# Output projection by seven block products: where the remaining sums over the merged activation are formed, and on which engine

A Trainium2 kernel in Tile, reviewed for correctness before it was run.

## The reference

~~~python
import math
import jax
import jax.numpy as jnp
from jax import lax
import numpy as np
D_MODEL = 1024
BATCH = 1
SEQ = 512
DEPTH = 1
SSM_WIDTH = 512
SSM_GROUP = 16
SSM_GROUPS = SSM_WIDTH // SSM_GROUP
SSM_STATE = 64
NSA_HEADS = 8
NSA_KV_HEADS = 2
NSA_REP = NSA_HEADS // NSA_KV_HEADS
HEAD_DIM = 64
NSA_WIDTH = NSA_HEADS * HEAD_DIM
KV_WIDTH = NSA_KV_HEADS * HEAD_DIM
CMP_BLOCK = 32
CMP_STRIDE = 16
CMP_HIDDEN = 128
SEL_BLOCK = 64
N_SELECT = 16
WINDOW = 512
Q_BLOCK = 128
N_BRANCH = 2
D_FF = 2816
CONV_WIDTH = 3
PLE_DIM = 256
EPS = 1e-6
NEG = -1e30
FORCE_BONUS = 100.0
OFF_SSM = 0
OFF_Q = OFF_SSM + SSM_WIDTH
OFF_KV = OFF_Q + NSA_WIDTH
OFF_NSA_GATE = OFF_KV + 6 * KV_WIDTH
OFF_MERGE = OFF_NSA_GATE + 3 * NSA_HEADS
IN_WIDTH = OFF_MERGE + N_BRANCH * D_MODEL
kernel_name = 'hybrid_s5_nsa_convffn_ple'
def rmsnorm(x, g):
    xf = x.astype(jnp.float32)
    y = xf * lax.rsqrt(jnp.mean(xf * xf, axis=-1, keepdims=True) + EPS)
    return (y * g.astype(jnp.float32)).astype(x.dtype)
def s5_mixer(u, a_re, a_im, log_dt, b_re, b_im, c_re, c_im, d_skip, w_glu):
    f32 = jnp.float32
    bsz, t, _ = u.shape
    uf = u.astype(f32)
    ug = uf.reshape(bsz, t, SSM_GROUPS, SSM_GROUP)
    lam = lax.complex(jnp.minimum(a_re.astype(f32), -1e-4), a_im.astype(f32))
    dt = jnp.exp(log_dt.astype(f32))[:, None]
    a_bar = jnp.exp(lam * dt)
    b_bar = lax.complex(b_re.astype(f32), b_im.astype(f32)) * ((a_bar - 1.0) / lam)[:, :, None]
    bu = lax.complex(jnp.einsum('btgc,gpc->btgp', ug, jnp.real(b_bar)),
                     jnp.einsum('btgc,gpc->btgp', ug, jnp.imag(b_bar)))
    a_seq = jnp.broadcast_to(a_bar, bu.shape)
    def combine(left, right):
        a_l, b_l = left
        a_r, b_r = right
        return a_r * a_l, a_r * b_l + b_r
    _, states = lax.associative_scan(combine, (a_seq, bu), axis=1)
    y = (jnp.einsum('gcp,btgp->btgc', c_re.astype(f32), jnp.real(states))
         - jnp.einsum('gcp,btgp->btgc', c_im.astype(f32), jnp.imag(states)))
    y = y.reshape(bsz, t, SSM_WIDTH) + d_skip.astype(f32) * uf
    y = jax.nn.gelu(y)
    y = y * jax.nn.sigmoid(y @ w_glu.astype(f32))
    return y.astype(u.dtype)
def compress_blocks(k, pe, w1, w2):
    bsz, g, t, dh = k.shape
    ch = k.reshape(bsz, g, t // CMP_STRIDE, CMP_STRIDE, dh)
    blocks = jnp.concatenate([ch[:, :, :-1], ch[:, :, 1:]], axis=3) + pe
    flat = blocks.reshape(bsz, g, blocks.shape[2], CMP_BLOCK * dh)
    return jax.nn.gelu(flat @ w1) @ w2
def nsa_mixer(q, kv, gate_logits, pe_k, pe_v, wk1, wk2, wv1, wv2):
    f32 = jnp.float32
    bsz, t, _ = q.shape
    G, R, dh = NSA_KV_HEADS, NSA_REP, HEAD_DIM
    nb = t // Q_BLOCK
    n_cmp = t // CMP_STRIDE - 1
    n_slc = t // SEL_BLOCK
    n_sel = min(N_SELECT, n_slc)
    qh = (q * (dh ** -0.5)).reshape(bsz, t, G, R, dh).transpose(0, 2, 3, 1, 4)
    kvh = kv.reshape(bsz, t, 6, G, dh).transpose(2, 0, 3, 1, 4)
    k_cmp, v_cmp, k_sel, v_sel, k_win, v_win = kvh[0], kvh[1], kvh[2], kvh[3], kvh[4], kvh[5]
    pos = jnp.arange(t)
    kc = compress_blocks(k_cmp, pe_k, wk1, wk2)
    vc = compress_blocks(v_cmp, pe_v, wv1, wv2)
    cmp_end = jnp.arange(n_cmp) * CMP_STRIDE + CMP_BLOCK - 1
    cmask = cmp_end[None, :] <= pos[:, None]
    s = jnp.einsum('bgrtd,bgnd->bgrtn', qh, kc).astype(f32)
    p_cmp = jnp.where(cmask, jax.nn.softmax(jnp.where(cmask, s, NEG), axis=-1), 0.0)
    o_cmp = jnp.einsum('bgrtn,bgnd->bgrtd', p_cmp.astype(vc.dtype), vc)
    starts = np.arange(n_cmp) * CMP_STRIDE
    sel_starts = np.arange(n_slc) * SEL_BLOCK
    overlap = jnp.asarray(((starts[:, None] < sel_starts[None, :] + SEL_BLOCK)
                           & (starts[:, None] + CMP_BLOCK > sel_starts[None, :])).astype(np.float32))
    imp = jnp.einsum('bgrtn,nj->bgtj', p_cmp, overlap)
    cur = pos // SEL_BLOCK
    blk = jnp.arange(n_slc)
    valid = blk[None, :] <= cur[:, None]
    forced = (blk[None, :] == 0) | (blk[None, :] == cur[:, None]) | (blk[None, :] == cur[:, None] - 1)
    score = jnp.where(valid, imp, -1.0) + jnp.where(forced, FORCE_BONUS, 0.0)
    _, sel_idx = lax.top_k(score, n_sel)
    n_keys = n_sel * SEL_BLOCK
    bi = jnp.arange(bsz)[:, None, None]
    gi = jnp.arange(G)[None, :, None]
    offs = jnp.arange(SEL_BLOCK)
    def sel_block(args):
        qb, ib, tb = args
        tok = (ib[..., None] * SEL_BLOCK + offs).reshape(bsz, G, Q_BLOCK * n_keys)
        kg = k_sel[bi, gi, tok].reshape(bsz, G, Q_BLOCK, n_keys, dh)
        vg = v_sel[bi, gi, tok].reshape(bsz, G, Q_BLOCK, n_keys, dh)
        m = tok.reshape(bsz, G, Q_BLOCK, n_keys) <= tb[None, None, :, None]
        sb = jnp.einsum('bgrqd,bgqkd->bgrqk', qb, kg).astype(f32)
        pb = jax.nn.softmax(jnp.where(m[:, :, None], sb, NEG), axis=-1)
        return jnp.einsum('bgrqk,bgqkd->bgrqd', pb.astype(vg.dtype), vg)
    q_blocks = qh.reshape(bsz, G, R, nb, Q_BLOCK, dh).transpose(3, 0, 1, 2, 4, 5)
    i_blocks = sel_idx.reshape(bsz, G, nb, Q_BLOCK, n_sel).transpose(2, 0, 1, 3, 4)
    t_blocks = pos.reshape(nb, Q_BLOCK)
    o_sel = lax.map(sel_block, (q_blocks, i_blocks, t_blocks))
    o_sel = o_sel.transpose(1, 2, 3, 0, 4, 5).reshape(bsz, G, R, t, dh)
    nw = WINDOW // Q_BLOCK
    def band(z):
        zb = jnp.pad(z.reshape(bsz, G, nb, Q_BLOCK, dh), ((0, 0), (0, 0), (nw, 0), (0, 0), (0, 0)))
        return jnp.concatenate([zb[:, :, j:j + nb] for j in range(nw + 1)], axis=3)
    kw = band(k_win)
    vw = band(v_win)
    kpos = ((jnp.arange(nb)[:, None] - nw) * Q_BLOCK + jnp.arange((nw + 1) * Q_BLOCK)[None, :])[:, None, :]
    qpos = t_blocks[:, :, None]
    wmask = (kpos >= 0) & (kpos <= qpos) & (qpos - kpos < WINDOW)
    qw = qh.reshape(bsz, G, R, nb, Q_BLOCK, dh)
    sw = jnp.einsum('bgrnqd,bgnkd->bgrnqk', qw, kw).astype(f32)
    pw = jax.nn.softmax(jnp.where(wmask, sw, NEG), axis=-1)
    o_win = jnp.einsum('bgrnqk,bgnkd->bgrnqd', pw.astype(vw.dtype), vw).reshape(bsz, G, R, t, dh)
    gates = jax.nn.sigmoid(gate_logits.astype(f32)).reshape(bsz, t, 3, G, R).transpose(2, 0, 3, 4, 1)[..., None]
    o = gates[0] * o_cmp + gates[1] * o_sel + gates[2] * o_win
    return o.transpose(0, 3, 1, 2, 4).reshape(bsz, t, NSA_WIDTH).astype(q.dtype)
def conv_ffn(x, w_up, conv_w, conv_b, w_down):
    hid = x @ w_up
    hid = lax.conv_general_dilated(hid, conv_w[:, None, :], window_strides=(1,),
                                   padding=[(CONV_WIDTH - 1, 0)],
                                   dimension_numbers=('NWC', 'WIO', 'NWC'),
                                   feature_group_count=hid.shape[-1]) + conv_b
    a, b = jnp.split(hid, 2, axis=-1)
    return (jax.nn.gelu(a) * b) @ w_down
def setup_inputs(seed: int = 0) -> dict:
    key = jax.random.key(seed)
    ks = jax.random.split(key, 40)
    f32 = jnp.float32
    L = DEPTH
    G, P, C = SSM_GROUPS, SSM_STATE, SSM_GROUP
    def nrm(k, shape, scale):
        return jax.random.normal(k, shape, f32) * scale
    return {
        'x': nrm(ks[0], (BATCH, SEQ, D_MODEL), 1.0),
        'p': nrm(ks[1], (DEPTH, BATCH, SEQ, PLE_DIM), 1.0),
        'g_mix': 1.0 + nrm(ks[2], (L, D_MODEL), 0.02),
        'w_in': nrm(ks[3], (L, D_MODEL, IN_WIDTH), D_MODEL ** -0.5),
        'ssm_a_re': -0.5 + nrm(ks[4], (L, G, P), 0.01),
        'ssm_a_im': math.pi * jnp.arange(P, dtype=f32) + nrm(ks[5], (L, G, P), 0.01),
        'ssm_log_dt': jax.random.uniform(ks[6], (L, G), f32, math.log(1e-3), math.log(1e-1)),
        'ssm_b_re': nrm(ks[7], (L, G, P, C), (2 * C) ** -0.5),
        'ssm_b_im': nrm(ks[8], (L, G, P, C), (2 * C) ** -0.5),
        'ssm_c_re': nrm(ks[9], (L, G, C, P), P ** -0.5),
        'ssm_c_im': nrm(ks[10], (L, G, C, P), P ** -0.5),
        'ssm_d': nrm(ks[11], (L, SSM_WIDTH), 1.0),
        'ssm_w_glu': nrm(ks[12], (L, SSM_WIDTH, SSM_WIDTH), SSM_WIDTH ** -0.5),
        'cmp_pe_k': nrm(ks[13], (L, CMP_BLOCK, HEAD_DIM), 0.02),
        'cmp_pe_v': nrm(ks[14], (L, CMP_BLOCK, HEAD_DIM), 0.02),
        'cmp_wk1': nrm(ks[15], (L, CMP_BLOCK * HEAD_DIM, CMP_HIDDEN), (CMP_BLOCK * HEAD_DIM) ** -0.5),
        'cmp_wk2': nrm(ks[16], (L, CMP_HIDDEN, HEAD_DIM), CMP_HIDDEN ** -0.5),
        'cmp_wv1': nrm(ks[17], (L, CMP_BLOCK * HEAD_DIM, CMP_HIDDEN), (CMP_BLOCK * HEAD_DIM) ** -0.5),
        'cmp_wv2': nrm(ks[18], (L, CMP_HIDDEN, HEAD_DIM), CMP_HIDDEN ** -0.5),
        'w_br_ssm': nrm(ks[19], (L, SSM_WIDTH, D_MODEL), SSM_WIDTH ** -0.5),
        'w_br_nsa': nrm(ks[20], (L, NSA_WIDTH, D_MODEL), NSA_WIDTH ** -0.5),
        'w_out': nrm(ks[21], (L, D_MODEL, D_MODEL), D_MODEL ** -0.5),
        'g_ffn': 1.0 + nrm(ks[22], (L, D_MODEL), 0.02),
        'w_up': nrm(ks[23], (L, D_MODEL, 2 * D_FF), D_MODEL ** -0.5),
        'conv_w': nrm(ks[24], (L, CONV_WIDTH, 2 * D_FF), CONV_WIDTH ** -0.5),
        'conv_b': nrm(ks[25], (L, 2 * D_FF), 0.01),
        'w_down': nrm(ks[26], (L, D_FF, D_MODEL), D_FF ** -0.5),
        'g_ple': 1.0 + nrm(ks[27], (L, D_MODEL), 0.02),
        'w_ple_gate': nrm(ks[28], (L, D_MODEL, D_MODEL), D_MODEL ** -0.5),
        'w_ple_proj': nrm(ks[29], (L, PLE_DIM, D_MODEL), PLE_DIM ** -0.5),
        'g_final': 1.0 + nrm(ks[30], (D_MODEL,), 0.02),
    }
def reference(x, p, g_mix, w_in, ssm_a_re, ssm_a_im, ssm_log_dt, ssm_b_re, ssm_b_im, ssm_c_re, ssm_c_im,
              ssm_d, ssm_w_glu, cmp_pe_k, cmp_pe_v, cmp_wk1, cmp_wk2, cmp_wv1, cmp_wv2, w_br_ssm, w_br_nsa,
              w_out, g_ffn, w_up, conv_w, conv_b, w_down, g_ple, w_ple_gate, w_ple_proj, g_final):
    h = x
    for i in range(DEPTH):
        n1 = rmsnorm(h, g_mix[i])
        z = n1 @ w_in[i]
        y_ssm = s5_mixer(z[..., OFF_SSM:OFF_Q], ssm_a_re[i], ssm_a_im[i], ssm_log_dt[i], ssm_b_re[i], ssm_b_im[i],
                         ssm_c_re[i], ssm_c_im[i], ssm_d[i], ssm_w_glu[i])
        y_nsa = nsa_mixer(z[..., OFF_Q:OFF_KV], z[..., OFF_KV:OFF_NSA_GATE], z[..., OFF_NSA_GATE:OFF_MERGE],
                          cmp_pe_k[i], cmp_pe_v[i], cmp_wk1[i], cmp_wk2[i], cmp_wv1[i], cmp_wv2[i])
        merge = jax.nn.sigmoid(z[..., OFF_MERGE:].astype(jnp.float32))
        mixed = merge[..., :D_MODEL] * (y_ssm @ w_br_ssm[i]) + merge[..., D_MODEL:] * (y_nsa @ w_br_nsa[i])
        h = h + mixed.astype(h.dtype) @ w_out[i]
        h = h + conv_ffn(rmsnorm(h, g_ffn[i]), w_up[i], conv_w[i], conv_b[i], w_down[i])
        gate = jax.nn.sigmoid(rmsnorm(h, g_ple[i]) @ w_ple_gate[i])
        h = h + gate * (p[i] @ w_ple_proj[i])
    return rmsnorm(h, g_final)
_drawn_inputs = setup_inputs
def setup_inputs(seed=0):
    import zlib
    import numpy as np
    out = dict(_drawn_inputs(seed))
    spreads = {}
    factors = {'g_mix': 8.0,
     'ssm_a_re': 200.0,
     'ssm_a_im': 77.128,
     'ssm_log_dt': 73.752,
     'ssm_b_re': 141.032,
     'ssm_b_im': 138.44,
     'ssm_c_re': 135.68,
     'ssm_c_im': 138.744,
     'cmp_pe_k': 8.0,
     'cmp_pe_v': 40.803,
     'g_ffn': 3.9,
     'conv_b': 7.834,
     'g_ple': 200.0,
     'g_final': 21.102}
    for name, (base, spread) in spreads.items():
        noise = np.random.default_rng([zlib.crc32(name.encode()), seed]).standard_normal(out[name].shape)
        drawn = base * np.exp(spread * noise) if base else spread * noise
        out[name] = jnp.asarray(drawn.astype(out[name].dtype))
    for name, factor in factors.items():
        out[name] = (out[name] * factor).astype(out[name].dtype)
    return out
~~~

## The kernel before

This version passed the check below.

Parts that the change does not touch are left out, as marked.

~~~python
import math
from contextlib import ExitStack
import concourse.bass as bass
import concourse.tile as tile
from concourse import mybir
from concourse._compat import with_exitstack
from concourse.masks import make_identity
F32 = mybir.dt.float32
F32R = mybir.dt.float32r
I32 = mybir.dt.int32
AF = mybir.ActivationFunctionType
ALU = mybir.AluOpType
AX = mybir.AxisListType
PSUM = bass.MemoryType.PSUM
MUL, ADD, SUB = ALU.mult, ALU.add, ALU.subtract
P = 128
T = 512
NQ = T // P
D = 1024
KD = D // P
H = 8
HD = 64
NCMP = 32
SSMW = 512
NPAIR = 16
L = 4
NCH = T // L
HC = NCH // 2
DFF = 2816
NF = DFF // P
PLE = 256
INW = 3864
OFF_Q = 512
OFF_KV = 1024
OFF_GATE = 1792
OFF_M = 1816
EPS = 1e-6
NEG = -1e30
MAGIC = 12582912.0
@with_exitstack
def hybrid_kernel(ctx: ExitStack, tc: tile.TileContext, A, out):
    nc = tc.nc
    V, G, S, PE = nc.vector, nc.gpsimd, nc.scalar, nc.tensor
# ... lines 44 to 63 left out
    def stg(o, a, s, b, op0, op1):
        k = len(o.shape) > 2
        if k not in gtmp:
            gtmp[k] = pP.tile([P, 8, NPAIR] if k else [P, NPAIR], F32, name=f"gt{k}")
# ... lines 68 to 78 left out
    def pool(name, bufs=1, side=None, space=None):
# ... lines 80 to 84 left out
        return tc.tile_pool(**kw)
# ... lines 86 to 89 left out
    BANKS = {"acc": 2, "s": 2, "t": 2, "o": 2}
    def bank(tag, name):
        return psp.tile([P, 512], F32, tag=tag, name=name, bufs=BANKS[tag])
    def slot(p, tag, shape, dt, name):
        return p.tile(shape, dt, tag=tag, name=name, bufs=1)
    pud = ctx.enter_context(pool("bounce", space=bass.MemoryType.DRAM))
    ident = cp.tile([P, P], F32, name="ident")
    make_identity(nc, ident)
    def small(tag, n=1, bufs=4):
        return cp.tile([P, n], F32, name=tag, tag=tag, bufs=bufs)
    sums = cp.tile([P, 8], F32, name="sums")
# ... lines 101 to 107 left out
    ROOT = 1 / math.sqrt(D)
    def square(junk, x, acc):
        S.activation(junk, x, AF.Square, scale=ROOT, accum_out=acc)
    def gvec(name, p):
        g = p.tile([P, D], F32, name="g_" + name)
# ... lines 113 to 141 left out
    def wraw(name, ld, row0, c0, kt, c, raw=None):
        if raw is None:
            raw = pw.tile([P, kt * c], F32, name="wr", tag="wr", bufs=3)
# ... lines 145 to 147 left out
    def wload(name, ld, row0, c0, kt, c, e=V, keep=None, raw=None):
        if raw is None:
            raw = wraw(name, ld, row0, c0, kt, c)
        if keep is None:
            hi = pw.tile([P, kt * c], F32R, name="wh", tag="wh").rearrange("p (k c) -> p k c", k=kt)
            lo = pw.tile([P, kt * c], F32R, name="wl", tag="wl").rearrange("p (k c) -> p k c", k=kt)
# ... lines 154 to 171 left out
    Uc = pS.tile([P, NPAIR, NCH], F32, name="Uc")
    COS, SIN = (pS.tile([P, 8, NPAIR], F32, name=n) for n in ("COS", "SIN"))
    PR, PI = (pS.tile([P, NPAIR, 5], F32, name=n) for n in ("PR", "PI"))
    rho4 = pS.tile([P, NPAIR], F32, name="rho4")
    dcol = pS.tile([P, 4], F32, name="dcol")
    bb = pS.tile([P, 2, NPAIR, 16], F32, name="bb")
    CT = pS.tile([P, 2, NPAIR, 16], F32, name="CT")
    tab = [pS.tile([P, NPAIR, HC], F32, name=f"tab{i}") for i in range(2)]
    ZZ = [[pS.tile([P, 4, L, 2, 16], F32, name=f"Z{i}{b}") for i in range(2)] for b in range(2)]
    CX = [[pS.tile([P, 4, 5, 2, 16], F32, name=f"CX{i}{b}") for i in range(2)] for b in range(2)]
    sP = ExitStack()
    pP = sP.enter_context(pool("ssm_prep", 1, "right"))
    braw = pP.tile([P, 2, NPAIR, 16], F32, name="braw")
    bt = pP.tile([P, NPAIR, 16], F32, name="bt")
    kr, ki = (pP.tile([P, NPAIR], F32, name=n) for n in ("kr", "ki"))
    prow = pP.tile([NPAIR, 3, P], F32, name="prow")
    dlog = pP.tile([NPAIR, 2], F32, name="dlog")
    drow = pP.tile([4, P], F32, name="drow")
    perow = pP.tile([NPAIR, 2, P], F32, name="perow")
    craw = pP.tile([P, 2, 4, 2, HD], F32, name="craw")
# ... lines 192 to 197 left out
    ones = pP.tile([P, P], F32, name="ones")
    V.memset(ones, 1.0)
    one = pP.tile([1, P], F32R, name="one")
# ... lines 201 to 205 left out
    grow2 = pP.tile([2 * KD, P], F32, name="grow2")
    gains = cp.tile([P, 2, KD], F32, name="gains")
# ... lines 208 to 210 left out
    odds = pa.tile([P, 128], F32, name="odds")
    gates = odds[:, :96].rearrange("p (q c) -> p q c", q=NQ)
    rowok, blk = odds[:, 96:97], odds[:, 100:104]
    WV = slot(pa, "kv", [P, 2, KD, 280], F32R, "WV")
# ... lines 215 to 227 left out
    VCOLS = ((OFF_KV + 384, 0, P, wv0[:, 0]),
# ... lines 229 to 262 left out
    prm = pP.tile([P, 3, NPAIR], F32, name="prm")
    def st(name, shape=(P, NPAIR), dt=F32, tag=None):
        return pP.tile(list(shape), dt, name=name, tag=tag or name)
# ... lines 266 to 298 left out
    def u_split(ct, part):
        if not part:
            uw.append([pw.tile([P, KD * P], F32R, name=n, tag=n).rearrange("p (k c) -> p k c", k=KD)
# ... lines 302 to 305 left out
    pjd = pud.tile([2, NQ, P, 512], F32, name="pjd")
    wp, eps = {}, {}
    def wp_tiles(h2):
        wp[h2] = [pw.tile([P, 2, 512], F32R, name=n, tag=n) for n in ("wh", "wl")]
# ... lines 310 to 324 left out
    def e_out(h2, qts):
        for qt in qts:
            t = stage[4 * h2 + qt]
            if t is None:
                t = pw.tile([P, 512], F32, name="pj", tag="mg")
# ... lines 330 to 398 left out
    with tc.manual_schedule(engines={mybir.EngineType.PE, mybir.EngineType.Activation, mybir.EngineType.DVE,
# ... lines 400 to 463 left out
        VV = slot(pa, "v8", [P, NQ, 2, 2, 2, HD], F32R, "VV")
# ... lines 465 to 494 left out
    ud = pud.tile([4, P, L, NCH], F32, name="ud")
    uhigh, ulow = [], []
    for ct in range(4):
# ... lines 498 to 501 left out
        un = pw.tile([P, L, NCH], F32, name="un", tag="mg")
# ... lines 503 to 548 left out
    FL = slot(pa, "ptc", [P, 2, 16, 2, NCMP], F32, "FL")
# ... lines 550 to 560 left out
    RC = [pS.tile([P, NPAIR], F32, name=f"RC{i}") for i in range(2)]
# ... lines 562 to 573 left out
    MID = HC // 2
# ... lines 575 to 588 left out
    maskb = pa.tile([P, T], F32, name="maskb")
    maskc = pa.tile([P, NQ, NCMP], F32, name="maskc")
# ... lines 591 to 615 left out
    def mt4(tag, n=NCH, bufs=1):
        return pM.tile([P, 4, n], F32, name=tag, tag=tag, bufs=bufs)
    SR = [pM.tile([P, 4, NCH + 1], F32, name=f"sr{i}") for i in range(2)]
    def ssm_quarter(q, afters):
        pq = slice(4 * q, 4 * q + 4)
        un = pM.tile([P, T], F32, name="un", tag="un")
# ... lines 622 to 626 left out
        def powers(dsts, n, m, p0, p1, b0, b1, ops, e, after):
# ... lines 628 to 630 left out
            for dst, x, y, op in zip(dsts, (c0, c1), (c1, c0), ops):
                u, v = (pM.tile([P, 4, n, 16], F32, name=f"{m}{i}", tag=f"{m}{i}") for i in range(2))
# ... lines 633 to 644 left out
        WB = []
# ... lines 646 to 660 left out
        def mh(tag):
            return pM.tile([P, 2, 4, HC], F32, name=tag, tag=tag, bufs=2)
# ... lines 663 to 679 left out
        dec = pM.tile([P, 4, HC], F32, name="dec", tag="dec")
# ... lines 681 to 684 left out
        for h in range(2):
            if h:
                c4 = [pM.tile([P, 4], F32, name=f"c4{i}", tag=f"c4{i}") for i in range(4)]
# ... lines 688 to 713 left out
    W2 = pa.tile([P, 2, HD], F32, name="W2")
    nc.sync.dma_start(W2[:, 0], dr("cmp_wk2", 0, [[HD, P], [1, HD]]))
    nc.sync.dma_start(W2[:, 1], dr("cmp_wv2", 0, [[HD, P], [1, HD]]))
    W2d = pa.tile([P, 2, HD], F32, name="W2d")
    def w2d():
        G.tensor_copy(W2d, W2[:, 0:1].to_broadcast([P, 2, HD]))
    KK = slot(pa, "kv", [P, 2, 2, T], F32R, "KK")
    KC = pa.tile([P, 2, 2, 64], F32R, name="KC")
    QT = slot(cp, "h16", [P, 4, 2, T], F32R, "QT")
# ... lines 723 to 749 left out
    def compress(i):
        hps = bank("acc", "hps")
        for c in range(2):
            if c == len(w1s[i]):
                w1s[i].append(w1load("cmp_wv1", 1, pw.tile([P, 8, P], F32, name="w1", tag="wr", bufs=3)))
# ... lines 755 to 758 left out
        h1 = pa.tile([P, 64], F32, name=f"hid{i}")
# ... lines 760 to 769 left out
        VC = slot(pa, "v4", [P, 2, 4, 2, HD], F32R, "VC")
        hid = pw.tile([P, 2, 4, NCMP], F32, name="hidv", tag="mg")
        V.tensor_copy(hid, h1.rearrange("p (g n) -> p g n", g=2)[:, :, None].to_broadcast([P, 2, 4, NCMP]))
        for g in range(2):
            PE.matmul(kps[:, 64 * g:64 * g + 64], hid[:, g].rearrange("p r n -> p (r n)"), W2[:, 1],
                      start=True, stop=True)
            vc = pw.tile([P, 4, HD], F32, name="vc", tag="mg")
# ... lines 777 to 802 left out
    VC = compress(1)
# ... lines 804 to 817 left out
    PTC = slot(pa, "ptc", [P, 2, 2, T], F32R, "PTC")
    def compressed(qt):
# ... lines 820 to 824 left out
        sc = pw.tile([P, H, NCMP], F32, name="cmps", tag="mg")
# ... lines 826 to 856 left out
    for hc in range(2):
        hi, lo = wload("ssm_w_glu", SSMW, 0, hc * 256, 4, 256, V)
        for cc in range(2):
# ... lines 860 to 864 left out
            sg, yg = (pw.tile([P, T], F32, name=n, tag="mg") for n in ("sg", "yg"))
# ... lines 866 to 872 left out
    t1s.append(slot(po, "t16", [P, 4, T], F32, "t1b"))
    sB = ExitStack()
    pt = sB.enter_context(pool("att", 2, "right"))
    class Unit:
        def __init__(self, h, br):
            self.h, self.br = h, br
            self.g, self.i, self.r0 = h // 4, h // 2, 64 * (h % 2)
            self.pr, self.ph, self.pl = {}, {}, {}
        def queries(self, prev):
            if self.br:
                self.QQ = prev.QQ
            else:
                self.QQ = pt.tile([P, 2, T], F32R, name="QQ", tag="QQ")
                for half in range(2):
                    nc.sync.dma_start(self.QQ[64 * half:64 * half + 64].bitcast(F32),
                                      QT[self.r0:self.r0 + 64, self.i].bitcast(F32))
        def scores(self, qt):
            w = P * (qt + 1)
            ps = bank("s", "sps")
            for x in range(2):
                PE.matmul(ps[:, :w], self.QQ[:, x, qt * P:(qt + 1) * P], KK[:, self.br, self.g, :w],
                          start=x == 0, stop=x == 1)
            pp = self.pr[qt] = pt.tile([P, w], F32, name=f"pr{qt}", tag=f"pr{qt}", bufs=3 if qt == NQ - 1 else 2)
            nb, su = small("nb", 1, 8), small("su", 1, 8)
            V.tensor_tensor_reduce(out=pp, in0=ps[:, :w], in1=maskb[:, T - w:], scale=-(HD ** -0.5), scalar=3e38,
                                   op0=ADD, op1=ALU.min, accum_out=nb)
            S.activation(pp, pp, AF.Exp, bias=nb, scale=-1.0, accum_out=su)
            V.reciprocal(su, su)
            c = 8 * (self.br + 1) + self.h
            ts(pp, pp, su, gates[:, qt, c:c + 1], MUL, MUL, G)
        def transposed(self, kt):
            w = T - kt * P
            ps = bank("t", "ptp")
            for qt in range(kt, NQ):
                PE.transpose(ps[:, (qt - kt) * P:(qt - kt + 1) * P],
                             self.pr[qt][:, kt * P:(kt + 1) * P], ident)
            self.ph[kt], self.pl[kt] = (pt.tile([P, T], F32R, name=n, tag=n, bufs=3)[:, :w] for n in ("ph", "pl"))
            split(self.ph[kt], self.pl[kt], ps[:, :w])
        def values(self, kt, prev):
            g = self.g
            if kt == NQ - 1:
                self.ops = prev.ops if self.br else bank("o", "ops")
                if not self.br:
                    vc = VC[:, g, self.h % 4].rearrange("p x d -> p (x d)")
                    PE.matmul(self.ops, vc, PTC[:, 0, g], start=True, stop=False)
                    PE.matmul(self.ops, vc, PTC[:, 1, g], start=False, stop=False)
            vv = VV[:, kt, self.br, g].rearrange("p x d -> p (x d)")
            PE.matmul(self.ops[:, kt * P:], vv, self.ph[kt], start=False, stop=False)
            PE.matmul(self.ops[:, kt * P:], vv, self.pl[kt], start=False, stop=self.br == 1 and kt == 0)
            if self.br == 1 and kt == 0:
                tmp = pw.tile([64, T], F32, name="otmp", tag="mg")
                copy(tmp, self.ops[64:128])
                tt(oT[self.r0:self.r0 + 64, self.i], self.ops[0:64], tmp, ADD)
    def ssm_branch(dt_, w):
        ps = bank("acc", "br")
        c = (dt_ % 2) * P
        for k in range(4):
            mm3(ps, w[0][:, k, c:c + P], w[1][:, k, c:c + P], y2[:, 0, k], y2[:, 1, k], k == 0, k == 3)
            yield
        stt(t1(dt_), t1(dt_), 1.0, ps, ADD, MUL)
    def ssm_branches(half):
        for d2 in (2 * half, 2 * half + 1):
            yield (lambda w, d2=d2: (ssm_branch(2 * d2 + dd, w) for dd in range(2))), \
                lambda d2=d2: wload("w_br_ssm", D, 0, d2 * 256, 4, 256, G)
    def gates_of(dst, i0, n):
        for i in range(n):
            yield (lambda w, i=i: [gate(dst(i), w)]), lambda i=i: gate_weights(i0 + i, V if i0 + i < 6 or i0 + i > 9 else G)
    def fillers():
        jobs = [*gates_of(lambda i: t1(4 + i), 4, 4), *ssm_branches(0), *ssm_branches(1),
                *gates_of(lambda i: t2()[:, i], 8, 8)]
        w = jobs[0][1]()
        for n, (steps, _) in enumerate(jobs):
            nxt = jobs[n + 1][1]() if n + 1 < len(jobs) else None
            for st_ in steps(w):
                yield from st_
            w = nxt
    t2s = []
    def t2():
        if not t2s:
            t2s.append(slot(po, "y16", [P, KD, T], F32, "t2"))
        return t2s[0]
    def last_pe():
        return next(i for i in reversed(nc.cur_bb.bb.instructions) if i.engine == mybir.EngineType.PE)
    fill = fillers()
    def filled(n):
        with tc.issue_after(last_pe()):
            for _ in range(n):
                next(fill, None)
    units = [Unit(h, br) for h in range(H) for br in range(2)]
    units[0].queries(None)
    for qt, n in zip(range(NQ), (2, 1, 1, 2)):
        units[0].scores(NQ - 1 - qt)
        filled(n)
    pend = None
    for n, u in enumerate(units):
        nxt = units[n + 1] if n + 1 < len(units) else None
        if nxt:
            nxt.queries(u)
        for i in range(NQ):
            kt = NQ - 1 - i
            u.transposed(kt)
            gate_at = last_pe()
            if pend:
                pend[0].values(pend[1], pend[2])
            if nxt:
                nxt.scores(kt)
            pend = (u, kt, units[n - 1] if n else None)
            with tc.issue_after(gate_at):
                for _ in range(1 if nxt else 2):
                    next(fill, None)
    filled(2)
    pend[0].values(pend[1], pend[2])
    heads_at = [last(e) for e in (mybir.EngineType.Activation, mybir.EngineType.DVE)]
    sB.close()
    pm_ = sY.enter_context(pool("mix", 1, "right"))
    oS = slot(pa, "kv", [P, 2, 4, T], F32R, "oS")
    with tc.issue_after(heads_at[0]), tc.issue_after(heads_at[1]):
        for i in range(4):
            split(oS[:, 0, i], oS[:, 1, i], oT[:, i])
    HT = T // 2
    w0h = slot(pm_, "w0", [P, KD, 512], F32R, "w0h")
    w0l = [slot(py, "y8", [P, 4, 512], F32R, "w0l0"), slot(pa, "v8", [P, 4, 512], F32R, "w0l1")]
    td = pud.tile([3, 2, P, 4 * 512], F32, name="td")
    def kept(n, p, hi, src, lo=None):
        lo = src if lo is None else lo
        copy(hi.bitcast(F32R), src)
        tt(lo.bitcast(F32R), src, hi.bitcast(F32R), SUB)
        for x, t in enumerate((hi, lo)):
            nc.sync.dma_start(td[n, x, :, p * 1024:(p + 1) * 1024], t.rearrange("p k c -> p (k c)"))
    def weight_sums(p):
        wq = slot(*((cp, "h16"), (pm_, "as"))[p], [P, 4, 2, 512], F32, "wq")
        b11, b12, b21, b22 = bs = [wq[:, n] for n in range(4)]
        for n, b in enumerate(bs):
            wraw("w_out", D, (4 * (n // 2) + 2 * p) * P, 512 * (n % 2), 2, 512, raw=b)
        for r in range(2):
            split(w0h[:, 4 * r + 2 * p:4 * r + 2 * p + 2], w0l[r][:, 2 * p:2 * p + 2], bs[2 * r])
        his = slot(pa, "ptc", [P, 2, 2, 512], F32, "his")
        tt(b11, b12, b11, SUB)
        tt(b12, b22, b12, SUB)
        kept(0, p, his[:, 0], b22, slot(pa, "v4", [P, 2, 512], F32, "stl"))
        tt(b22, b22, b11, SUB)
        kept(1, p, his[:, 1], b12)
        tt(b21, b21, b22, SUB)
        kept(2, p, his[:, 0], b21)
        return b22, b11
    wsums = []
    for p in range(2):
        for _ in range(16 * p):
            next(fill, None)
        wsums.append(weight_sums(p))
    for _ in fill:
        pass
    def operand(n, dst):
        for x, t in enumerate(dst):
            nc.sync.dma_start(t.rearrange("p k c -> p (k c)").bitcast(F32), td[n, x])
        return dst
    def whole(p, tag, name):
        t = slot(p, tag, [P, 2, 4, 512], F32R, name)
        return t[:, 0], t[:, 1]
    def quarters(t):
        return t[:, 0], t[:, 1]
    bT2, bT1 = whole(pn, "nh", "bT2"), whole(pn, "nl", "bT1")
    def later(*more):
        after = ExitStack()
        for e in (mybir.EngineType.DVE, mybir.EngineType.Activation, *more):
            after.enter_context(tc.issue_after(last(e)))
        return after
    def summed_weights(i, dst):
        for p in range(2):
            split(*(x[:, 2 * p:2 * p + 2] for x in dst), wsums[p][i])
    s2f = slot(pa, "v4", [P, 4, HT], F32, "s2f")
    LOW, HIGH = slice(0, HT), slice(HT, T)
    for d2 in range(4):
        hi, lo = wload("w_br_nsa", D, 0, d2 * 256, 4, 256, V)
        for dd in range(2):
            dt_ = 2 * d2 + dd
            ps = bank(either(), "br")
            for k in range(4):
                c = dd * P
                mm3(ps, hi[:, k, c:c + P], lo[:, k, c:c + P], oS[:, 0, k], oS[:, 1, k], k == 0, k == 3)
            mg = t2()[:, dt_]
            stt(mg, mg, 1.0, ps, ADD, MUL)
            tt(mg, mg, t1(dt_), ADD, G if dt_ < 6 else V)
        m = t2()
        if d2 == 0:
            with later():
                summed_weights(0, bT2)
        elif d2 == 1:
            a11 = quarters(slot(py, "t8", [P, 2, 4, HT], F32R, "a11"))
            split(*a11, m[:, :4, LOW])
            tt(m[:, :4, LOW], m[:, :4, LOW], m[:, :4, HIGH], SUB)
            with later():
                summed_weights(1, bT1)
            as_ = slot(pm_, "as", [P, 2, 2, 4, HT], F32R, "as")
            a12, s2 = (quarters(as_[:, i]) for i in range(2))
        elif d2:
            k, h = slice(2 * d2 - 4, 2 * d2 - 2), slice(2 * d2, 2 * d2 + 2)
            split(a12[0][:, k], a12[1][:, k], m[:, h, LOW])
            tt(s2f[:, k], m[:, h, HIGH], m[:, k, LOW], SUB)
            split(s2[0][:, k], s2[1][:, k], s2f[:, k])
            tt(m[:, k, HIGH], m[:, k, HIGH], m[:, h, HIGH], ADD, G)
            tt(m[:, h, LOW], m[:, h, LOW], s2f[:, k], SUB, G)
    s14 = slot(pa, "kv", [P, 2, 2, 4, HT], F32R, "s14")
    s1, s4 = (quarters(s14[:, i]) for i in range(2))
    crow = pw.tile([44, 4, P], F32, name="crow", tag="mg")
    cvp = cp.tile([P, 4, 44], F32, name="cvp")
    for i in range(3):
        nc.sync.dma_start(crow[:, i], dr("conv_w", i * 2 * DFF, [[P, 44], [1, P]]))
    nc.sync.dma_start(crow[:, 3], dr("conv_b", 0, [[P, 44], [1, P]]))
    xg = slot(pa, "ptc", [P, 2, D], F32, "xg")
    hres = slot(cp, "h16", [P, NQ, D], F32, "hres")
    for qt in range(NQ):
        nc.sync.dma_start(hres[:, qt], dr("x", qt * P * D, [[D, P], [1, D]]))
    u = slot(pa, "v4", [P, 2, 512], F32, "u")
    ss2 = cp.tile([P, 32], F32, name="ss2")
    def squared2(qp, j, hf):
        n = 4 * qp + 2 * j + hf
        square(pw.tile([P, 512], F32, name="sq", tag="mg"), halves(hres[:, 2 * qp + j])[hf], ss2[:, n:n + 1])
    ups = {}
    def up_weights(f, kept=()):
        wab = []
        for ab in range(2):
            keep = kept[2 * ab:2 * ab + 2] or None
            wab.append(wload("w_up", 2 * DFF, 0, ab * DFF + f * P, KD, P, V if f < 2 else (V, G)[ab], keep=keep))
        ups[f] = wab, []
    def up(f, t0, t1_):
        wab, pss = ups[f]
        if not pss:
            pss += [bank(either(), "ua"), bank("s", "ub")]
        for ab in range(2):
            hi, lo = wab[ab]
            for k in range(KD):
                mm3(pss[ab][:, t0:t1_], hi[:, k], lo[:, k], n2h[:, k, t0:t1_], n2l[:, k, t0:t1_],
                    k == 0, k == KD - 1)
    def wo(tags, a, b):
        for j in range(2):
            ps = bank(tags[j], "wo")
            for k in range(4):
                c = slice(j * P, j * P + P)
                mm3(ps, a[0][:, k, c], a[1][:, k, c], b[0][:, k], b[1][:, k], k == 0, k == 3)
            yield j, ps
    def onto(half, j, hf, x, e=None):
        y = hres[:, 2 * half + j, hf * 512:hf * 512 + 512]
        if e is None:
            stt(y, x, 0.5, y, MUL, ADD)
        else:
            tt(y, y, x, ADD, e)
    ordered = ExitStack()
    ordered.enter_context(tc.manual_schedule(engines={mybir.EngineType.PE}))
    for j, ps in wo("ss", a11, (w0h[:, :4], w0l[0])):
        S.activation(u[:, j], ps, AF.Copy, scale=0.5)
        onto(0, j, 0, ps)
    with later():
        split(*s1, m[:, :4, HIGH])
        split(*s4, m[:, 4:, LOW])
    for j, ps in wo(("acc", "o"), a12, (w0h[:, 4:], w0l[1])):
        onto(0, j, 0, ps)
        squared2(0, j, 0)
    ps = bank("t", "cvps")
    for i in range(4):
        PE.transpose(ps[:, i * 44:(i + 1) * 44], crow[:, i], ident[:44, :44])
    V.tensor_copy(cvp.rearrange("p a b -> p (a b)"), ps[:, :176])
    with later():
        b22 = operand(0, [slot(p_, t, [P, 4, 512], F32R, "b22" + x) for p_, t, x in ((py, "y8", "h"), (pa, "v8", "l"))])
    for j, ps in wo("ss", s2, bT2):
        stt(u[:, j], ps, 0.5, u[:, j], MUL, ADD)
        onto(1, j, 0, u[:, j], V)
    sa = slot(po, "t16", [P, 2, 2, 4, HT], F32R, "sa")
    s3, a22 = (quarters(sa[:, i]) for i in range(2))
    with later():
        split(*s3, m[:, :4, LOW])
        split(*a22, m[:, 4:, HIGH])
        up_weights(0)
        bT3 = operand(1, whole(pm_, "w0", "bT3"))
    for j, ps in wo(("acc", "o"), s1, bT1):
        stt(u[:, j], ps, 0.5, u[:, j], MUL, ADD)
        onto(0, j, 1, u[:, j], V)
    bT4 = operand(2, whole(po, "y16", "bT4"))
    w1 = slot(pm_, "as", [P, 4, KD, P], F32R, "w1")
    with later():
        up_weights(1, [w1[:, n] for n in range(4)])
    for j, ps in wo("ss", s4, b22):
        onto(0, j, 1, ps)
        squared2(0, j, 1)
    n2h = slot(pn, "nh", [P, KD, T], F32R, "n2h")
    n2l = slot(pn, "nl", [P, KD, T], F32R, "n2l")
    def norm2(qp):
        for j in range(2):
            x = ss2[:, 4 * qp + 2 * j:4 * qp + 2 * j + 2]
            scaled(xg[:, j], hres[:, 2 * qp + j], rstd_of(x[:, 0:1], x[:, 1:2]))
    def turned2(qp, banks):
        to_t([xg[:, j] for j in range(2)], 2 * qp, 0, lambda x, k, q, w: (n2h, n2l)[x][:, k, q * P:q * P + w],
             banks, "tt??")
    norm2(0)
    for j, ps in wo(("acc", "o"), s3, bT3):
        onto(1, j, 1, ps)
        onto(1, j, 0, ps)
    for j in range(2):
        onto(1, j, 1, u[:, j], G)
        squared2(1, j, 1)
    turned2(0, range(4))
    for j, ps in wo("ss", a22, bT4):
        onto(1, j, 0, ps)
        squared2(1, j, 0)
    norm2(1)
    up(0, 0, 256)
    turned2(1, range(4))
    up(1, 0, 256)
    up(0, 256, 512)
    up(1, 256, 512)
    ordered.close()
    sY.close()
    sA.close()
    pf = ctx.enter_context(pool("ffn", 1, "right"))
    sums3 = pf.tile([P, 64], F32, name="sums3")
    free = {1: [f"S{i}" for i in range(20)], 2: [f"B{i}" for i in range(21)]}
    class Slot:
        def __init__(self, name, n, dt=F32, tag=None):
            self.n, self.tag = n, tag or free[n].pop(0)
            self.t = pf.tile([P, n * 512], dt, tag=self.tag, name=name, bufs=1)
        def parts(self, n=2):
            return self.t.rearrange("p (k c) -> p k c", k=n)
        def done(self):
            free[self.n].append(self.tag)
    NP = NF // 2
    NR = 5
    hid = []
    class Plain:
        def __init__(self):
            self.t = [Slot(f"ffp{n}", 2, F32R) for n in range(2)]
            self.A = [[t.parts()[:, x] for x in range(2)] for t in self.t]
            self.tmp = None
        def add(self, e, x, y):
            tt(x, x, y, MUL, G)
            split(*self.A[e], x)
        def done(self):
            for t in self.t:
                t.done()
    class Summed:
        def __init__(self):
            self.a = Slot("ffa", 2, F32R)
            self.s2 = Slot("ffs2", 1, F32R)
            self.s14, self.s23 = Slot("ffs14", 1), Slot("ffs23", 1)
            self.S1, self.S4 = self.s14.t[:, :HT], self.s14.t[:, HT:]
            self.A22, self.S3 = self.s23.t[:, :HT], self.s23.t[:, HT:]
            a = self.a.t.rearrange("p (x e t) -> p x e t", x=2, e=2)
            self.A = [(a[:, 0, e], a[:, 1, e]) for e in range(2)]
            self.S2 = (self.s2.t[:, :HT], self.s2.t[:, HT:])
        def add(self, e, x, y):
            tt(x[:, :HT], x[:, :HT], y[:, :HT], MUL, G)
            tt(self.A22 if e else self.S1, x[:, HT:], y[:, HT:], MUL, G)
            split(*self.A[e], x[:, :HT])
            if e == 0:
                tt(self.S3, x[:, :HT], self.S1, SUB)
                return
            tt(x[:, HT:], self.A22, self.S3, SUB)
            split(*self.S2, x[:, HT:])
            tt(self.S4, x[:, :HT], x[:, HT:], SUB)
            tt(self.S1, self.S1, self.A22, ADD)
        def split_sums(self):
            self.s23x = Slot("s23x", 2, F32R)
            p_ = self.s23x.parts()
            split(p_[:, 0], p_[:, 1], self.s23.t)
            self.s23.done()
            res = []
            for x in (self.S1, self.S4):
                res.append(Slot("s14x", 1, F32R))
                split(res[-1].t[:, :HT], res[-1].t[:, HT:], x)
            self.s1x, self.s4x = res
            self.s14.done()
            self.S1, self.S4 = ((t.t[:, :HT], t.t[:, HT:]) for t in res)
            self.A22, self.S3 = ((p_[:, 0, c], p_[:, 1, c]) for c in (slice(0, HT), slice(HT, T)))
    cvs = [free[2].pop(0) for _ in range(2)]
    def convolved(f):
        pss, p_ = ups[f][1], f // 2
        if f % 2 == 0:
            hid.append(Plain() if p_ < NR else Summed())
        cv = Slot("cv", 2, tag=cvs[f % 2]).parts()
        for ab in range(2):
            ps, c, t = pss[ab], ab * NF + f, cv[:, ab]
            S.activation(t, ps, AF.Identity, bias=cvp[:, 3, c:c + 1], scale=cvp[:, 2, c:c + 1])
            stt(t[:, 1:], ps[:, :T - 1], cvp[:, 1, c:c + 1], t[:, 1:], MUL, ADD)
            stt(t[:, 2:], ps[:, :T - 2], cvp[:, 0, c:c + 1], t[:, 2:], MUL, ADD)
        S.activation(cv[:, 0], cv[:, 0], AF.Gelu_apprx_tanh)
        hid[p_].add(f % 2, cv[:, 0], cv[:, 1])
    for f in range(1, NF):
        if f == 1:
            convolved(0)
        else:
            up_weights(f)
            up(f, 0, 512)
        convolved(f)
        if f >= NF - 2:
            free[2].append(cvs[f % 2])
    D0, D1 = slice(0, 512), slice(512, 1024)
    NSET = 4
    uh = slot(pn, "nh", [P, NSET, 2, 512], F32R, "uh")
    ul = slot(pn, "nl", [P, NSET, 2, 512], F32R, "ul")
    b1, b2, u4, us_at = {}, {}, {}, {}
    with tc.manual_schedule(engines={mybir.EngineType.PE}):
        def load_b(c):
            b1[c], b2[c] = Slot("b1", 2), Slot("b2", 2)
            for i, t in enumerate((b1[c], b2[c])):
                wraw("w_down", D, 2 * c * P, i * 512, 2, 512, raw=t.parts())
        def sums_b(c):
            x, y = b1[c].parts(), b2[c].parts()
            e = pw.tile([P, 2 * 512], F32, name="ue", tag="wr", bufs=3).rearrange("p (k c) -> p k c", k=2)
            tt(e[:, 0], y[:, 0], x[:, 0], SUB)
            tt(e[:, 1], y[:, 1], e[:, 0], SUB)
            split(uh[:, c % NSET], ul[:, c % NSET], e)
            if c < NR + 2:
                u4[c] = pw.tile([P, 512], F32, name="u4", tag="mg")
            else:
                us_at[c] = Slot("u4", 1)
                u4[c] = us_at[c].t
            tt(u4[c], e[:, 1], x[:, 1], SUB)
            tt(y[:, 0], y[:, 1], y[:, 0], SUB)
        cb = [bank(t, "dn0") for t in ("t", "t", "acc", "o")], [bank(t, "dn1") for t in ("s", "s", "acc", "o")]
        for c in range(NR):
            for i in range(2):
                hi, lo = wload("w_down", D, 2 * c * P, i * 512, 2, 512)
                sched = [(e, qt) for e in range(2) for qt in range(NQ)]
                if c == NR - 1:
                    sched = [(e, qt) for qt in range(NQ) for e in range(2)]
                for e, qt in sched:
                    qs_ = slice(qt * P, (qt + 1) * P)
                    mm3(cb[i][qt], hid[c].A[e][0][:, qs_], hid[c].A[e][1][:, qs_], hi[:, e], lo[:, e],
                        c + e == 0, c == NR - 1 and e == 1)
            hid[c].done()
            n = c + NR
            load_b(n)
            if c:
                hid[n - 1].split_sums()
            if c != NSET - 1:
                sums_b(min(n, NR + NSET - 1))
        for i in range(2):
            for qt in range(NQ):
                cs = (D0, D1)[i]
                tt(hres[:, qt, cs], hres[:, qt, cs], cb[i][qt], ADD)
        acc = {n: [bank(t, f"p{n}") for t in ts_] for n, ts_ in ((2, "tt"), (1, ("acc", "o")), (6, "ss"), (5, ("acc", "o")))}
        def product(n, c, lhs, rhs, js=(0, 1)):
            for j in js:
                x = slice(j * P, (j + 1) * P)
                mm3(acc[n][j], lhs[0][:, x], lhs[1][:, x], rhs[0], rhs[1], c == NR, c == NP - 1)
        def onto(qt, cs, x, op=ADD, e=V):
            tt(hres[:, qt, cs], hres[:, qt, cs], x, op, e)
        WG, n3, pjs = [], {}, {}
        order = [(hf, qt) for qp in range(2) for hf in range(2) for qt in (2 * qp, 2 * qp + 1)]
        def n3_(x, k, q, w):
            s_ = n3[q // 2, x, k // n3w[q // 2]]
            return s_.parts(n3w[q // 2])[:, k % n3w[q // 2], (q % 2) * P:(q % 2) * P + w]
        n3w = (4, 4)
        def prepare():
            yield
# ... lines 1327 to 1389 left out
        def pair_of_weights():
# ... lines 1391 to 1394 left out
            return [pw.tile([P, 2, 512], F32R, name=n, tag=n) for n in ("wh", "wl")]
# ... lines 1396 to 1464 left out
        def gated(hf, qt, amid=()):
            pj = pjs[hf, qt]
            pieces = ((0, 256), (256, 256)) if hf and qt == NQ - 1 else ((0, 512),)
            for i, (c0, w) in enumerate(pieces):
# ... lines 1469 to 1483 left out
                square(pw.tile([P, 512], F32, name="sq", tag="mg")[:, :w], hres[:, qt, hc], ss[qt][:, x:x + 1])
# ... lines 1485 to 1487 left out
            if hf == 1:
                xn = pw.tile([P, D], F32, name="xf", tag="wr", bufs=3)
# ... lines 1490 to 1501 left out
TCARGS = {"schedule_with_timeline_sim": True}
_INS = ['x', 'p', 'g_mix', 'w_in', 'ssm_a_re', 'ssm_a_im', 'ssm_log_dt', 'ssm_b_re', 'ssm_b_im', 'ssm_c_re', 'ssm_c_im',
        'ssm_d', 'ssm_w_glu', 'cmp_pe_k', 'cmp_pe_v', 'cmp_wk1', 'cmp_wk2', 'cmp_wv1', 'cmp_wv2', 'w_br_ssm', 'w_br_nsa',
        'w_out', 'g_ffn', 'w_up', 'conv_w', 'conv_b', 'w_down', 'g_ple', 'w_ple_gate', 'w_ple_proj', 'g_final']
_OUTS = [((1, 512, 1024), 'float32')]
def kernel(**inputs):
# ... lines 1508 to 1514 left out
    for name in _INS:
        a = _np.ascontiguousarray(inputs[name])
        arrays[f"in_{name}_dram"] = a
        args[name] = nc.dram_tensor(f"in_{name}_dram", a.shape, _mybir.dt.from_np(a.dtype), kind="ExternalInput").ap()
    outs = []
    for i, (shape, dtype) in enumerate(_OUTS):
        dt = _mybir.dt.from_np(_np.dtype(dtype))
        outs.append(nc.dram_tensor(f"out_{i}_dram", shape, dt, kind="ExternalOutput").ap())
# ... lines 1523 to 1528 left out
~~~

## The change

The output projection is computed with seven block products, whose left operands are quarters of the merged activation `m` and sums and differences of them. The change takes the last two in-place updates of `m` out of the `w_br_nsa` loop, where they ran on the Pool engine in two pieces each. They become two whole-width Vector instructions, placed just before the splits of `s1` and `s4` that consume them. This shortens the work ahead of the first product and lets the Vector engine form the sums while the tensor engine is already multiplying.

~~~diff
--- before.py
+++ after.py
@@ -1069,10 +1069,8 @@
             k, h = slice(2 * d2 - 4, 2 * d2 - 2), slice(2 * d2, 2 * d2 + 2)
             split(a12[0][:, k], a12[1][:, k], m[:, h, LOW])
             tt(s2f[:, k], m[:, h, HIGH], m[:, k, LOW], SUB)
             split(s2[0][:, k], s2[1][:, k], s2f[:, k])
-            tt(m[:, k, HIGH], m[:, k, HIGH], m[:, h, HIGH], ADD, G)
-            tt(m[:, h, LOW], m[:, h, LOW], s2f[:, k], SUB, G)
     s14 = slot(pa, "kv", [P, 2, 2, 4, HT], F32R, "s14")
     s1, s4 = (quarters(s14[:, i]) for i in range(2))
     crow = pw.tile([44, 4, P], F32, name="crow", tag="mg")
     cvp = cp.tile([P, 4, 44], F32, name="cvp")
@@ -1122,8 +1120,10 @@
     for j, ps in wo("ss", a11, (w0h[:, :4], w0l[0])):
         S.activation(u[:, j], ps, AF.Copy, scale=0.5)
         onto(0, j, 0, ps)
     with later():
+        tt(m[:, :4, HIGH], m[:, :4, HIGH], m[:, 4:, HIGH], ADD)
+        tt(m[:, 4:, LOW], m[:, 4:, LOW], s2f, SUB)
         split(*s1, m[:, :4, HIGH])
         split(*s4, m[:, 4:, LOW])
     for j, ps in wo(("acc", "o"), a12, (w0h[:, 4:], w0l[1])):
         onto(0, j, 0, ps)
~~~

## The check

The check is the build for the chip, then a run in the instruction-level simulator with its race detector on. The run must end, and the outputs must be finite and agree with the reference within bounds. The ways it can end:

A. it passes
B. a data race: two accesses to the same memory (SBUF, PSUM or DRAM) that nothing orders, a PSUM bank conflict among them
C. a semaphore race: a wait that different increments can meet, or an increment or clear that is not ordered with a wait and can change what the wait sees
D. deadlock or hang: instructions wait on each other for ever, whether the build finds the cycle, the simulator stops, or the run times out
E. NaN or inf turns up in an output or on the way
F. wrong values: finite, but they differ from the reference by more than the check allows
G. a read of memory that was never written or still holds another tile's data, or an access out of bounds
H. the build refuses the kernel: no space, an operand or instruction that the hardware rules do not allow, or a check of the builder such as low-precision accumulation
I. the chip stops the program with an error

## The review, before the run

**Arithmetic.** For `d2` = 2 and 3 the removed lines covered `k` = 0:2, 2:4 and `h` = 4:6, 6:8. The new lines cover `:4` and `4:` at once, so the elements are the same.
- Between the old and new places nothing reads `m[:, :4, HIGH]` or `m[:, 4:, LOW]` expecting the updated value.
- The `a12` split reads `m[:, h, LOW]` before the update in both versions.
- At `d2 == 3`, `s2f` reads `m[:, 2:4, LOW]` and `m[:, 6:8, HIGH]`, which neither removed line wrote.
- `s3` and `a22` read quarters that the moved lines leave alone. Values are safe if the program can be scheduled.

**Shapes, dtypes, initialisation.** Every operand is `[P, 4, 256]` fp32 in SBUF, and all four `k` rows of `s2f` are written by the end of the loop. Safe.

**`m` (slot `y16`).** The next tenant, `bT4`, is written after all the splits of `m`. Safe.

**`s14` (slot `kv`).** It replaces `oS`, whose last readers are the branch matmuls. Unchanged.

**`s2f` (slot `v4` of `pa`, one buffer).** This place deserves the least trust. `s2f = slot(pa, "v4", [P, 4, HT], F32, "s2f")` and `u = slot(pa, "v4", [P, 2, 512], F32, "u")` share one tag with `bufs=1`.

Before the change, the last reader of `s2f` was inside the `d2` loop, ahead of any write of `u`. Now `tt(m[:, 4:, LOW], m[:, 4:, LOW], s2f, SUB)` stands after `S.activation(u[:, j], ps, AF.Copy, scale=0.5)`, the first write of `u`. The slot is freed only when every accessor of `s2f` is done, so that ACT write must wait for an instruction that comes later in the code.

This alone is not a cycle, because the subtraction does not read `u` and ready work may be reordered. What could tie the subtraction to the ACT write:

1. The `later()` block puts its Vector instructions behind the last Vector instruction traced so far. That is the `stt` of `onto(0, 1, 0, ps)`, the second trip of the `a11` loop.
2. That `stt` reads the same PSUM bank that `S.activation(u[:, 1], ps, ...)` reads just before it. The Trainium skill's page "PSUM — Partial Sum Buffer" says ACT and Vector accesses to one bank and quadrant collide even when both are reads. The scheduler serialises any same-bank pair of two engines within one tensor, so the `stt` follows the activation in traced order. The earlier version passed with the race detector on, and nothing else visible orders these two reads. That supports the edge being real.
3. `S.activation(u[:, 1], ...)`, like `u[:, 0]`, needs `u` to hold the `v4` slot.
4. `u` gets `v4` only after `s2f` is released, which needs the subtraction of step 1.

The chain closes: subtraction → `stt` of trip 1 → activation into `u[:, 1]` → slot `v4` → release of `s2f` → subtraction. Trip 0's activation into `u[:, 0]` needs the same slot. There is one buffer and two tenants, and no other slot can break the loop. The build's slot allocation should find that nothing can proceed.

If read-read pairs on a bank were not ordered, the `stt`s and the subtraction could run first. `u` would then be filled late and the kernel would pass. That is the main way out.

**Stale read of `s2f`.** This would need the slot to change hands while a reader is outstanding. The release depends on all accessors, so a blocked schedule is likelier than a read of `u`'s bytes.

**PSUM banks and PE order.** PE order is manual. The two `s` banks of the `a11` loop can be filled without `u`, so PE does not start the problem. The `a12` product uses `acc` and `o` and is not involved.

**Semaphores.** All are generated, and the change adds none by hand.

Chances: A 11%, B 2%, C 1%, D 79%, E 1%, F 1%, G 3%, H 2%, I 0%.

Forecast: D.

## The result

The version deadlocked.

~~~text
DeadlockException: Deadlock detected!
Tile bT4_4581 (needed by I-4582, InstDMACopy from kernel.py::1027) is waiting for a slot of tag 'y16' of pool 'att_out' (bufs=1); all of that tag's slots are held by t2_3856.
Tile wr_4589 (needed by I-4590, InstDMACopy from kernel.py::146) is waiting for a slot of tag 'wr' (without tag= or offset=, a tile's tag is its name) of pool 'weights' (bufs=3); all of that tag's slots are held by wr_4536, wr_4542, wr_4585.
Tile u_4419 (needed by I-4436, InstActivation from kernel.py::1121) is waiting for a slot of tag 'v4' of pool 'attn_in' (bufs=1); all of that tag's slots are held by s2f_4238.
Tile wo_4501 (needed by I-4502, InstMatmult from kernel.py::76) is waiting for a slot of tag 's' of pool 'psum' (bufs=2); all of that tag's slots are held by wo_4423, wo_4438.
If the tiles on a line above must be live at the same time, raise bufs= for their tag or give some of them another tag.
  line 1523, in kernel: with _tile.TileContext(nc, **TCARGS) as tc:
~~~

## The repair

A later version passed the same check. Against the failing version:

~~~diff
--- before.py
+++ after.py
@@ -1013,19 +1013,20 @@
         tt(b22, b22, b11, SUB)
         kept(1, p, his[:, 1], b12)
         tt(b21, b21, b22, SUB)
         kept(2, p, his[:, 0], b21)
         return b22, b11
     wsums = []
     for p in range(2):
         for _ in range(16 * p):
             next(fill, None)
-        wsums.append(weight_sums(p))
+        with tc.issue_after(heads_at[0]), tc.issue_after(heads_at[1]):
+            wsums.append(weight_sums(p))
     for _ in fill:
         pass
     def operand(n, dst):
         for x, t in enumerate(dst):
             nc.sync.dma_start(t.rearrange("p k c -> p (k c)").bitcast(F32), td[n, x])
         return dst
     def whole(p, tag, name):
         t = slot(p, tag, [P, 2, 4, 512], F32R, name)
         return t[:, 0], t[:, 1]
@@ -1064,18 +1065,21 @@
             with later():
                 summed_weights(1, bT1)
             as_ = slot(pm_, "as", [P, 2, 2, 4, HT], F32R, "as")
             a12, s2 = (quarters(as_[:, i]) for i in range(2))
         elif d2:
             k, h = slice(2 * d2 - 4, 2 * d2 - 2), slice(2 * d2, 2 * d2 + 2)
             split(a12[0][:, k], a12[1][:, k], m[:, h, LOW])
             tt(s2f[:, k], m[:, h, HIGH], m[:, k, LOW], SUB)
             split(s2[0][:, k], s2[1][:, k], s2f[:, k])
+    with later():
+        tt(m[:, :4, HIGH], m[:, :4, HIGH], m[:, 4:, HIGH], ADD)
+        tt(m[:, 4:, LOW], m[:, 4:, LOW], s2f, SUB)
     s14 = slot(pa, "kv", [P, 2, 2, 4, HT], F32R, "s14")
     s1, s4 = (quarters(s14[:, i]) for i in range(2))
     crow = pw.tile([44, 4, P], F32, name="crow", tag="mg")
     cvp = cp.tile([P, 4, 44], F32, name="cvp")
     for i in range(3):
         nc.sync.dma_start(crow[:, i], dr("conv_w", i * 2 * DFF, [[P, 44], [1, P]]))
     nc.sync.dma_start(crow[:, 3], dr("conv_b", 0, [[P, 44], [1, P]]))
     xg = slot(pa, "ptc", [P, 2, D], F32, "xg")
     hres = slot(cp, "h16", [P, NQ, D], F32, "hres")
@@ -1115,20 +1119,18 @@
             stt(y, x, 0.5, y, MUL, ADD)
         else:
             tt(y, y, x, ADD, e)
     ordered = ExitStack()
     ordered.enter_context(tc.manual_schedule(engines={mybir.EngineType.PE}))
     for j, ps in wo("ss", a11, (w0h[:, :4], w0l[0])):
         S.activation(u[:, j], ps, AF.Copy, scale=0.5)
         onto(0, j, 0, ps)
     with later():
-        tt(m[:, :4, HIGH], m[:, :4, HIGH], m[:, 4:, HIGH], ADD)
-        tt(m[:, 4:, LOW], m[:, 4:, LOW], s2f, SUB)
         split(*s1, m[:, :4, HIGH])
         split(*s4, m[:, 4:, LOW])
     for j, ps in wo(("acc", "o"), a12, (w0h[:, 4:], w0l[1])):
         onto(0, j, 0, ps)
         squared2(0, j, 0)
     ps = bank("t", "cvps")
     for i in range(4):
         PE.transpose(ps[:, i * 44:(i + 1) * 44], crow[:, i], ident[:44, :44])
     V.tensor_copy(cvp.rearrange("p a b -> p (a b)"), ps[:, :176])
~~~

## Which parts matter

Each of these was run through the same check:

- only the part of the repair at lines 1022 to 1022 (from `wsums.append(weight_sums(p))`) of the failing version: deadlocked, as before
- only the part of the repair at lines 1073 to 1073 (from `s14 = slot(pa, "kv", [P, 2, 2, 4, HT], F32R, "s14")`) of the failing version: deadlocked, as before
- only the part of the repair at lines 1124 to 1125 (from `tt(m[:, :4, HIGH], m[:, :4, HIGH], m[:, 4:, HIGH], ADD)`) of the failing version: gave wrong values ("output 0 (1, 512, 1024): relative error 8.613e-01 (under 2e-2 is asked for); farthest at (0, 36, 687): -53.19382858276367 for 64.92733001708984")
- the repair without its part at lines 1022 to 1022 (from `wsums.append(weight_sums(p))`) of the failing version: passed the check
- the repair without its part at lines 1073 to 1073 (from `s14 = slot(pa, "kv", [P, 2, 2, 4, HT], F32R, "s14")`) of the failing version: gave wrong values ("output 0 (1, 512, 1024): relative error 8.613e-01 (under 2e-2 is asked for); farthest at (0, 36, 687): -53.19382858276367 for 64.92733001708984")
- the repair without its part at lines 1124 to 1125 (from `tt(m[:, :4, HIGH], m[:, :4, HIGH], m[:, 4:, HIGH], ADD)`) of the failing version: deadlocked, as before

## Why

**The fault.** Two tiles share one slot of one tag:

`s2f = slot(pa, "v4", [P, 4, HT], F32, "s2f")`
`u = slot(pa, "v4", [P, 2, 512], F32, "u")`

`slot` gives each tag `bufs=1`. In code order the relevant lines are:

1. `tt(s2f[:, k], ...)` and the `s2` splits in the `d2` loop, which write and read `s2f`.
2. `S.activation(u[:, j], ps, AF.Copy, scale=0.5)`, the first write of `u`.
3. `onto(0, j, 0, ps)`, a Vector `stt` reading the same `ps`.
4. `tt(m[:, 4:, LOW], m[:, 4:, LOW], s2f, SUB)` inside `with later():`, now the last reader of `s2f`.

So the waiter (2) stands before the last use of the holder (4). The tool says this directly: `u_4419`, needed by an `InstActivation` from `kernel.py::1121`, waits for tag `v4`, which is held by `s2f_4238`. Line 1121 of the failing version is the `u` activation.

The instruction numbers place it in trip 0. After `wo_4423` come twelve numbers (4 `k` steps of `mm3`, at three each), then I-4436, then one number for the `stt`, and then `wo_4438`.

The subtraction does not read `u`, so something else must hold it back. `later()` puts the block's Vector instructions behind the last Vector instruction traced, which is the trip 1 `stt`. That `stt` reads the bank that the trip 1 activation reads just before it, and same-bank accesses of one tensor by two engines are serialised. The activation needs `u` to hold `v4`. The cycle is: subtraction → `stt` → activation into `u` → `v4` → release of `s2f` → subtraction.

The other lines of the message fit as consequences:
- The two `s` banks stay held by `wo_4423` and `wo_4438`, because their activations cannot run. The next product on `s` therefore waits (`wo_4501`).
- `t2` holds `y16`, because the updates and splits of `m` are stuck. `bT4` therefore waits.
- The `wr` wait concerns weight loads traced further on, around `bT4`.

**The repair.** Two of its parts belong together. One deletes the two `tt` lines after the `a11` loop. The other puts them in a `later()` block right after the `d2` loop. The last read of `s2f` then precedes the first write of `u` in the code. The Vector instruction it is placed behind belongs to the branch loop, and nothing there waits for `u`.

The runs settle what each part does:
- Deleting the lines alone ends the deadlock but gives wrong values (relative error 8.613e-01), because `s1` and `s4` are then split from quarters of `m` that were never updated.
- Adding the early copies alone still deadlocks, because the late reader remains.
- The repair without the deletion deadlocks. The repair without the early copies gives the same wrong values.

The part around `wsums.append(weight_sums(p))` has nothing to do with the fault. Alone it still deadlocks, and the repair without it passes.

This is a cure: the same sums are formed, and the circular order is gone. Of the two moved lines only the `SUB` reads `s2f`, so by the code it alone closes the cycle. Leaving the `ADD` line in the late place was not run.

**Not settled.** The message names the waiting tiles but not the edge that holds the subtraction behind the activation. That the edge comes from `later()` plus the serialised bank reads is read from the code and the scheduler's rules. The helpers `last` and `tt` are left out. Three alternatives were not run: giving `u` its own tag, taking the late lines out of `later()`, and leaving them late but on `G`, which `later()` there does not order.

## On a chip

No program is built, so nothing reaches a chip. By the code, the same order carried out as waits would hang there too: Activation would wait for a Vector subtraction queued behind a Vector `stt` that itself waits for that activation. The Trainium skill's page "Debugging Trainium Hangs" lists an unsatisfiable set of dependencies as a cause of hangs; no chip run is shown.

## The review in hindsight

The review was right. The step that decided it was asking which tile takes the `v4` slot after `s2f`, and noticing that `S.activation(u[:, j], ps, AF.Copy, scale=0.5)` now stands before the last reader of `s2f`. It did not stop at the shared slot: "This alone is not a cycle, because the subtraction does not read `u`". It then looked for the edge that pins the subtraction, and found it in `later()` and the shared PSUM bank.

The tool's `v4` line names exactly this waiter and holder. The remark that the `a11` banks can be filled without `u` also fits, since the message shows both `s` banks held and the next product on `s` waiting for one. The bank edge was an inference, and the review said so by giving the way out if it did not exist. The runs confirm the outcome without naming that edge.

## What to carry to other kernels

When an instruction is moved later, list every tile it reads or writes and look up each tile's tag and `bufs`. If such a tag has one buffer and another tile of that same tag is first written between the old place and the new one, the move makes that write wait for a later instruction. Then check whether anything, such as an ordering block together with a shared bank, puts the moved instruction behind the waiting write, since that order and the slot wait together make the cycle. Here, moving the last reader back ahead of the next tenant's first write cured it; deleting the moved lines exchanged the deadlock for wrong values.
